# AdaLN block with Fourier, attention, memory, convolution, recurrence and routed experts

A Trainium2 kernel in raw Bass, and a series of changes to it. Each change is traced through the code, then its result is given.

The kernel traces one program in Python: its helpers append instructions to five engine queues, and `Engine.run` returns a (semaphore, tick) pair that later instructions pass to `wait` as a producer. Activations live in one 144 KB-per-partition arena cut by `region`, and `half` names the same bytes through separate float32r tensors for split-precision matmuls. Weight slabs of 8 KB are loaded by the SP queue into slots; `done` hands a slot back with its last reader, and `refill` queues the next load behind that reader. PSUM banks rotate through a pool in which each bank carries the ticks of its readers. The late branches (two recurrence directions, convolution, memory attention, output projections, routing) are Python generators advanced by `steps` or interleaved by `together`, and the experts run after them.

## The inputs

The reference program's inputs, by name, type and shape:

~~~text
x: float32 [1, 256, 1024]
c: float32 [1, 1024]
ctx: float32 [1, 256, 1024]
c_ctx: float32 [1024]
w_ada: float32 [1, 1024, 6144]
b_ada: float32 [1, 6144]
norm1_g: float32 [1, 1024]
norm2_g: float32 [1, 1024]
w_in: float32 [1, 1024, 2048]
q_norm_g: float32 [1, 64]
k_norm_g: float32 [1, 64]
rpb: float32 [1, 8, 15, 31]
w_branch_gate: float32 [1, 1024, 2048]
w_fourier_out: float32 [1, 512, 1024]
w_attn_out: float32 [1, 512, 1024]
w_out: float32 [1, 1024, 1024]
w_mlp1: float32 [1, 1024, 4096]
w_mlp2: float32 [1, 4096, 1024]
mem_2: float32 [1, 256, 1024]
norm_mix_g_2: float32 [1, 1024]
norm_mem_g_2: float32 [1, 1024]
w_in_2: float32 [1, 1024, 2560]
w_mk_2: float32 [1, 1024, 256]
w_mv_2: float32 [1, 1024, 256]
conv_w_2: float32 [1, 31, 384]
conv_b_2: float32 [1, 384]
conv_ln_g_2: float32 [1, 384]
conv_ln_b_2: float32 [1, 384]
shift_mu_2: float32 [1, 2, 1536]
decay_w0_2: float32 [1, 2, 384]
decay_up_2: float32 [1, 2, 64, 384]
iclr_a0_2: float32 [1, 2, 384]
iclr_up_2: float32 [1, 2, 64, 384]
gate_up_2: float32 [1, 128, 384]
k_k_2: float32 [1, 384]
k_a_2: float32 [1, 384]
r_k_2: float32 [1, 6, 64]
lnx_g_2: float32 [1, 384]
lnx_b_2: float32 [1, 384]
w_out_2: float32 [1, 1024, 1024]
norm_ffn_g_2: float32 [1, 1024]
w_router_2: float32 [1, 1024, 16]
w_e_gate_2: float32 [1, 16, 1024, 1024]
w_e_up_2: float32 [1, 16, 1024, 1024]
w_e_down_2: float32 [1, 16, 1024, 1024]
final_norm_g_2: float32 [1024]
~~~

## The kernel

This version passes the check below. Parts that the changes do not touch are left out, as marked.

~~~python
from collections import deque
from contextlib import ExitStack
import numpy as np
import concourse.bass as bass
from concourse import mybir
F32 = mybir.dt.float32
F32R = mybir.dt.float32r
U8 = mybir.dt.uint8
ALU = mybir.AluOpType
ACT = mybir.ActivationFunctionType
AX = mybir.AxisListType
DECAY = 0.606531
SLAB = 2048
PACK = [
    ("c2", 16), ("bada", 48), ("n1", 8), ("n2", 8), ("qg", 64), ("kg", 64), ("nmix", 8), ("nmem", 8),
    ("convw", 93), ("convb", 3), ("lng", 3), ("lnb", 3), ("smu", 24), ("dw0", 6), ("ia0", 6), ("kk", 3),
    ("ka", 3), ("rk", 3), ("nffn", 8), ("fing", 8), ("lnxg", 384), ("lnxb", 384), ("wr", 128),
    ("dup", 384), ("iup", 384), ("gup", 384),
]
CONST = [
    ("ident", 128), ("ones", 128), ("blk", 128), ("dftc", 256), ("dftn", 1024), ("cos", 128), ("sin", 128),
    ("amask", 64), ("iota", 32), ("ind2", 2),
]
LEVELS = 7
WIN2 = (5, 6, 8, 9, 4, 0, 7, 1, 2, 3)
def offsets(table):
    at, out = 0, {}
    for name, n in table:
        out[name] = (at, n)
        at += n
    return out, at
SLABS = [("ada", 24), ("win", 8), ("gate", 8), ("fo", 2), ("ao", 2), ("wo", 4), ("m1", 16), ("m2", 16),
         ("win2", 10), ("mk", 1), ("mv", 1), ("wo2", 4), ("gu", 128), ("ed", 64)]
HALVED = ("win", "gate", "fo", "ao", "wo", "m1", "m2", "win2")
def slab_order():
    order = [("ada", s) for s in range(8)]
    order += [("win", s) for s in (4, 5, 2, 3, 6, 7, 0, 1)]
    for s in range(8):
        order += [("gate", s), ("ada", 8 + 2 * s), ("ada", 9 + 2 * s)]
    order += [("fo", 0), ("fo", 1), ("ao", 0), ("ao", 1)]
    order += [("wo", s) for s in range(4)]
    order += [("mk", 0)] + [("m1", s) for s in range(16)] + [("m2", s) for s in range(16)] + [("mv", 0)]
# ... lines 43 to 50 left out
class Engine:
    def __init__(self, sem):
        self.queue, self.sem, self.tick, self.passed = [], sem, 0, {}
    def wait(self, producers):
        need, left = {}, [producers]
        while left:
            p = left.pop()
            if isinstance(p, tuple) and len(p) == 2 and isinstance(p[1], int):
                need[p[0]] = max(need.get(p[0], 0), p[1])
            elif p is not None:
                left.extend(p)
        for sem, value in need.items():
            if self.passed.get(sem, 0) < value:
                self.passed[sem] = value
                self.queue.append(lambda e, s=sem, v=value: e.wait_ge(s, v))
    def run(self, fn, *producers):
        self.wait(producers)
        self.tick += 1
        self.queue.append(lambda e, f=fn, s=self.sem: f(e).then_inc(s, 1))
        return (self.sem, self.tick)
    def quiet(self, fn, *producers):
        self.wait(producers)
        self.queue.append(fn)
    def load(self, out, src, sem, value, *producers):
        self.wait(producers)
        self.queue.append(lambda e: e.dma_start(out, src).then_inc(sem, 16))
        return (sem, value)
def build(nc, xT, cT, memT, pack, bias, const, masks, w, out):
    PO, PN = offsets(PACK)
    CO, CN = offsets(CONST)
    ctx = ExitStack()
    with ctx:
        def sb(name, shape, dt=F32):
            return ctx.enter_context(nc.sbuf_tensor(name, shape, dt))
        def sem(name):
            return ctx.enter_context(nc.semaphore(name))
        NRING = 5
        AR = 144 * 256
# ... lines 89 to 92 left out
        with ExitStack() as names:
            halved = [names.enter_context(nc.sbuf_tensor(f"half{i}", [128, SLAB], F32R))
# ... lines 95 to 97 left out
        banks = [ctx.enter_context(nc.psum_tensor(f"bank{i}", [128, 512], F32)) for i in range(8)]
        PE, AC, DV, PL, SP = (Engine(sem(n)) for n in ("s_pe", "s_act", "s_dve", "s_pool", "s_sp"))
        def pk(name):
            a, n = PO[name]
            return packt[:, a:a + n]
# ... lines 103 to 106 left out
        def tiny(n):
            a = small_at[0]
            small_at[0] += n
            assert small_at[0] <= 820
            return small[:, a:a + n]
        def region(kb, *dims):
            n = int(np.prod(dims))
            a = int(kb * 256)
            assert a + n <= AR, (kb, dims)
            v = arena[:, a:a + n]
            names = "abcd"[:len(dims)]
            if len(dims) > 1:
                v = v.rearrange(f"p ({' '.join(names)}) -> p {' '.join(names)}",
                                **{names[i]: dims[i] for i in range(len(dims))})
            return v
        MUL, ADD, SUB = ALU.mult, ALU.add, ALU.subtract
        ALL = slice(None)
# ... lines 124 to 126 left out
        def bank():
            i, readers = pool.popleft()
            return i, banks[i], readers
        def free(i, *readers):
            pool.append((i, list(readers)))
        slots = deque()
# ... lines 133 to 135 left out
        landed, extra = {}, []
        def refill():
            while slots and pending:
                place, s, used, readers = slots.popleft()
                name, n = pending.popleft()
                t = SP.load(place, w[name][n], s, 16 * (used + 1), readers)
                landed[(name, n)] = (place, t, s, used + 1)
        def add_slot(view, *readers):
            s = sem(f"s_x{len(extra)}")
            extra.append(s)
            slots.append((view, s, 0, list(readers)))
            return s
# ... lines 148 to 151 left out
        def done(name, n, reader):
            place, t, s, used = landed.pop((name, n))
            if (name, n) in halves and halves[(name, n)][0].offset not in stale:
                hi_free.append((halves[(name, n)][0], [reader]))
            for v, x in once:
                if s is x:
                    hi_free.append((v, [reader]))
                    return
            slots.append((place, s, used, [reader]))
            refill()
        hi_free, halves, stale = deque([(region(136, SLAB), [])]), {}, []
        once = [(v, add_slot(v)) for v in (region(120, SLAB), region(128, SLAB))]
        slots.rotate(2)
        to_cut = deque(x for x in slab_order() if x[0] in HALVED)
        def half(v):
            width = NRING * SLAB if v.name == "ring" else AR
            row, at = divmod(v.offset, width)
            assert v.ap[0][0] == width
            return bass.AP(halved[at // SLAB + (0 if v.name == "ring" else NRING)], row * SLAB + at % SLAB,
                           [(SLAB, v.ap[0][1])] + list(v.ap[1:]))
        def halve(hi, v, *producers, eng=None):
            a = act(half(hi), v, ACT.Copy, *producers)
            return [a, tt(eng or DV, half(v), v, half(hi).bitcast(F32), SUB, a)]
        def on_pool(x):
            return x == ("win", 4) or x[0] == "gate" or x[0] == "win2" and len(to_cut) % 2
        def cut():
            x = to_cut.popleft()
            v, readers = hi_free.popleft()
            place, t, _, _ = landed[x]
            halves[x] = (v, halve(v, place, t, readers, eng=PL if on_pool(x) else DV))
        def ahead():
            while hi_free and to_cut and to_cut[0] in landed:
                cut()
        def slab2(name, n, k):
            refill()
            if (name, n) not in halves:
                cut()
            ahead()
            hi, t = halves[(name, n)]
            return [half(v.rearrange("p (k n) -> p k n", k=k)) for v in (hi, landed[(name, n)][0])], t
        def three(pairs):
# ... lines 193 to 195 left out
        def mm(dst, pairs, *producers, each=()):
            PE.wait(producers)
            last = len(pairs) - 1
            for j, (l, r) in enumerate(pairs):
                if each and j % (len(pairs) // len(each)) == 0:
                    PE.wait(each[j // (len(pairs) // len(each))])
                f = lambda e, l=l, r=r, j=j: e.matmul(dst, l, r, start=(j == 0), stop=(j == last))
                if j < last:
                    PE.quiet(f)
                else:
                    t = PE.run(f)
            return t
        def quarters(b, left, wv, k, *producers):
            PE.wait(producers)
            for q in range(4):
                f = lambda e, q=q: e.matmul(b[32 * q:32 * q + 32, :], left[q], wv[:, q, :], start=(k == 0),
# ... lines 212 to 217 left out
        def turn(dst, src, *producers):
            return PE.run(lambda e: e.transpose(dst, src, ident), *producers)
        def act(dst, src, func, *producers, bias=0.0, scale=1.0, accum=None):
            if accum is None:
                return AC.run(lambda e: e.activation(dst, src, func, bias=bias, scale=scale), *producers)
            return AC.run(lambda e: e.activation(dst, src, func, bias=bias, scale=scale, accum_out=accum),
                          *producers)
        def copy(eng, dst, src, *producers):
            if eng is AC:
                return act(dst, src, ACT.Copy, *producers)
            return eng.run(lambda e: e.tensor_copy(dst, src), *producers)
        def tt(eng, dst, a, b, op, *producers):
            return eng.run(lambda e: e.tensor_tensor(dst, a, b, op), *producers)
        def ts(eng, dst, a, s1, s2, op0, op1, *producers):
            if op1 is None:
                return eng.run(lambda e: e.tensor_scalar(dst, a, s1, None, op0), *producers)
            return eng.run(lambda e: e.tensor_scalar(dst, a, s1, s2, op0, op1), *producers)
        def stt(dst, a, s, b, op0, op1, *producers):
            return DV.run(lambda e: e.scalar_tensor_tensor(dst, a, s, b, op0, op1), *producers)
        def rsq(dst, src, scale, eps, *producers):
            a = ts(DV, dst, src, scale, eps, ALU.mult, ALU.add, *producers)
            b = act(dst, dst, ACT.Sqrt, a)
            c = DV.run(lambda e: e.reciprocal(dst, dst), b)
            return a, c
        X = region(0, 8, 256)
        C = region(8, 8, 256)
        HX = region(16, 8, 512)
        TH = region(32, 16, 256)
        BI = region(48, 64, 64)
        V = region(64, 4, 512)
        QT = region(72, 4, 256)
        KT = region(76, 4, 512)
        QN = region(84, 4, 512)
        FT = region(92, 4, 256)
        O = region(92, 2, 512)
        YF = region(96, 4, 256)
        YA = region(100, 4, 256)
        P = region(104, 3, 512)
        PT = region(110, 3, 512)
        UC = region(104, 2, 4, 256)
        CQ = region(116, 2, 64)
        SQ = region(116.5, 2, 64)
        CK = region(117, 2, 64)
        SK = region(117.5, 2, 64)
        RS = region(118, 512)
        SQR = region(32, 8, 512)
        n0 = PO["nmix"][0]
        t_pack = AC.load(packt[:, 0:n0], pack[:, 0:n0], sem("s_pack"), 16)
        t_x = AC.load(X, xT, sem("s_x"), 16)
        t_id = AC.load(constt[:, 0:256], const[:, 0:256], sem("s_id"), 16)
        t_c = AC.load(C, cT, sem("s_c"), 16)
        refill()
        t_const = [t_id, (sem("s_const"), 16)]
        t_pack2 = (sem("s_pack2"), 16)
        cwide = region(100, 256)
        c2v = cwide.rearrange("p (k m) -> p k m", k=8)
        t_c2 = PL.run(lambda e: e.memset(cwide, 0.0))
        c2 = tiny(16)
        a = act(c2, pk("c2"), ACT.Tanh, t_pack, scale=0.5)
        a = ts(DV, c2, c2, 0.5, 0.5, MUL, ADD, a)
        t_c2 = tt(DV, c2v[:, :, 0:2], c2.rearrange("p (k b) -> p k b", k=8),
                  pk("c2").rearrange("p (k b) -> p k b", k=8), MUL, a, t_c2)
        mod = tiny(96).rearrange("p (m b) -> p m b", m=48)
        bada = pk("bada")
        MR0, MR = region(112, 512), region(118, 512)
        def ada(part, k0, n, b, readers):
            for k in range(k0, k0 + n):
                wv, t = slab("ada", 8 * part + k, 4)
                last = quarters(b, [c2v[:, k, :]] * 4, wv, k, t, t_c2, readers)
                done("ada", 8 * part + k, last)
            return last
        def ada_end(part, i, b, last, mr_free, MR=MR):
            e = copy(AC, MR, b[:, :], last, mr_free)
            free(i, e)
            i, b, rd = bank()
            for j in range(4):
                t = turn(b[:, j * 128:(j + 1) * 128], MR[:, j * 128:(j + 1) * 128], e, rd, t_id)
            m = tt(DV, mod[:, 16 * part:16 * part + 16, :].rearrange("p (q j) b -> p q j b", q=4),
                   b[:, :].rearrange("p (j q m) -> p q j m", j=4, q=4)[:, :, :, 0:2],
                   bada[:, 16 * part:16 * part + 16].rearrange("p (q j) -> p q j", q=4).unsqueeze(3)
                   .to_broadcast([128, 4, 4, 2]), ADD, t)
            free(i, m)
            return t, m
        ai, ab, ard = bank()
        def unit(v, at, eng, *producers):
            q = act(SQR[:, :, at], v, ACT.Square, *producers)
            bi, b, rd = bank()
            t = mm(b[:, 0:256], [(ones, SQR[:, k, at]) for k in range(8)], q, t_id, rd)
            fr, t = rsq(RS[:, at], b[:, 0:256], 1.0 / 1024, 1e-6, t)
            free(bi, fr)
            return tt(eng, HX[:, :, at], v, RS[:, at].unsqueeze(1).to_broadcast([128, 8, 256]), MUL, t)
        xn0 = unit(X, slice(0, 256), DV, t_x)
        ada(0, 0, 4, ab, ard)
        xn1 = unit(C, slice(256, 512), PL, t_c)
        last = ada(0, 4, 4, ab, ard)
        SP.load(constt[:, 256:CN], const[:, 256:CN], *t_const[1])
        cut()
        t_mr, t = ada_end(0, ai, ab, last, None, MR0)
        t_mr = [xn0, xn1]
        gs1 = tiny(16).rearrange("p (m b) -> p m b", m=8)
        t = stt(gs1, mod[:, 8:16, :], 1.0, pk("n1").unsqueeze(2).to_broadcast([128, 8, 2]), ADD, MUL, t)
        HXH = [C, region(48, 8, 256)]
        def hx(k, t0, t1):
            h = t0 // 256
            return half(HXH[h][:, k, t0 - 256 * h:t1 - 256 * h]), half(HX[:, k, t0:t1])
        t_hx, t_hc = [], []
        for k in range(8):
            x = HX[:, k, 0:256]
            a = act(half(HXH[0][:, k, :]), x, ACT.Identity, t, xn0, xn1, scale=gs1[:, k, 0:1], bias=mod[:, k, 0:1])
            b_ = ts(DV, x, x, gs1[:, k, 0:1], mod[:, k, 0:1], MUL, ADD, a)
            t_hx.append([a, tt(DV, half(x), x, half(HXH[0][:, k, :]).bitcast(F32), SUB, b_)])
        ahead()
        for k in range(8):
            x = HX[:, k, 256:512]
            a = act(half(HXH[1][:, k, :]), x, ACT.Identity, t, xn1, scale=gs1[:, k, 1:2], bias=mod[:, k, 1:2])
            b_ = ts(PL, x, x, gs1[:, k, 1:2], mod[:, k, 1:2], MUL, ADD, a)
            t_hc.append([a, tt(DV, half(x), x, half(HXH[1][:, k, :]).bitcast(F32), SUB, b_)])
        t_h = t_hx
        qg, kg = pk("qg"), pk("kg")
        def tables(g, dc, ds, scale):
            gg = tiny(64)
            a = ts(PL, gg, g, scale, 0.0, MUL, ADD, t_pack)
# ... lines 340 to 351 left out
        QNR = region(32, 6, 512)
# ... lines 353 to 448 left out
        YFH = region(84, 4, 256)
# ... lines 450 to 543 left out
        MEM = region(24, 8, 256)
# ... lines 545 to 548 left out
        YAH = region(88, 4, 256)
# ... lines 550 to 560 left out
        MG = C
        M2 = region(48, 4, 512)
        MGH = region(104, 8, 256)
# ... lines 564 to 589 left out
        class Norm:
            def __init__(self, src, sq):
                self.src, self.sq, self.k = src, sq, 0
                self.i, self.b, self.rd = bank()
            def square(self, k, *producers):
                return act(self.sq[:, k, :], self.src[:, k, :], ACT.Square, *producers)
            def add(self, t):
                k = self.k
                f = lambda e: e.matmul(self.b[:, 0:256], ones, self.sq[:, k, :], start=(k == 0), stop=(k == 7))
                self.t = PE.run(f, t, self.rd)
                self.k += 1
            def end(self, rs, *producers):
                fr, t = rsq(rs, self.b[:, 0:256], 1.0 / 1024, 1e-6, self.t, *producers)
                free(self.i, fr)
                return t
        def norm(src, producers, sq, rs, *sq_free):
            n = Norm(src, sq)
            for t in [n.square(k, producers[k], *sq_free) for k in range(8)]:
                n.add(t)
            return n.end(rs)
        SQM = region(56, 8, 256)
# ... lines 611 to 636 left out
        MF = region(104, LEVELS * 384 + 512)
# ... lines 638 to 640 left out
        H = region(16, 8, 256)
        HH = SQ2
# ... lines 643 to 651 left out
        KH = region(64, 2, 256)
        VH = region(66, 2, 256)
# ... lines 654 to 674 left out
        A = region(32, 32, 256)
        AH = region(68, 32, 256)
# ... lines 677 to 693 left out
        for s in range(16):
# ... lines 695 to 697 left out
            c = s // 2
            PE.wait([t, rd] + t_a[8 * (s % 2):8 * (s % 2) + 8])
            pairs = three((both(wv, ALL, k), [half(v[:, 16 * (s % 2) + k, :]) for v in (AH, A)]) for k in range(16))
            for k, (x, y) in enumerate(pairs):
# ... lines 702 to 727 left out
        MIX = region(8, 8, 256)
        PF = region(24, 12, 256)
        VAL = region(68, 3, 256)
        GA = region(80, 3, 256)
        RAW = region(83.5, 4, 258)
        P2 = region(96, 2, 512)
        PT2 = region(100, 2, 512)
        QH = region(104, 2, 256)
        O2S = region(133, 2, 256)
        CR = region(135, 256)
        U = region(136, 3, 288)
        CA = region(139.5, 3, 256)
        CM = region(142.5, 256)
        CSQ = region(10, 3, 256)
        KK = region(36, 3, 256)
        RRK = region(39, 3, 256)
        AA = region(42, 3, 256)
        LW = region(45, 3, 256)
        X1 = region(48, 3, 256)
        RHS = [region(51 + 1.5 * d, 384) for d in range(2)]
        KD = [region(54 + 3 * d, 3, 256) for d in range(2)]
        SA = [region(60 + 1.5 * d, 384) for d in range(2)]
        VV = [region(100 + 3 * d, 6, 128) for d in range(2)]
        KR = [region(106 + 12 * d, 6, 2, 128) for d in range(2)]
        BG = [region(112 + 12 * d, 6, 2, 128) for d in range(2)]
        VN = region(130, 2, 384)
        BGN = [region(16 + 3 * d, 2, 384) for d in range(2)]
        ST = [region((22, 42)[d], 3, 128) for d in range(2)]
        G = region(36, 2, 384)
        Y = region(45, 2, 384)
        XX = [region(64 + 18 * d, 6, 2, 128) for d in range(2)]
        LN = [region(70 + 18 * d, 6, 2, 128) for d in range(2)]
        MQ = [region(76 + 18 * d, 6, 2, 128) for d in range(2)]
# ... lines 761 to 776 left out
        win2_last = [None]
        def in_step(s):
            wv, t = slab2("win2", s, 8)
            i, b, rd = bank()
            o = []
            for j in range(2):
                last = mm(b[:, j * 256:(j + 1) * 256],
                          three((both(wv, ALL, k, slice(j * 128, (j + 1) * 128)), (half(HH[:, k, :]), half(H[:, k, :])))
                                for k in range(8)), t, rd, each=t_h)
            done("win2", s, last)
            win2_last[0] = last
            for j in range(2):
                c = 2 * s + j
                bv = b[:, j * 256:(j + 1) * 256]
                if c < 2:
                    t_q2[c] = copy(AC, QH[:, c, :], bv, last)
                    o.append(t_q2[c])
                elif c < 5:
                    t_val[c - 2] = copy(AC, VAL[:, c - 2, :], bv, last, t_mlp)
                    o.append(t_val[c - 2])
                elif c < 8:
                    t_ga[c - 5] = act(GA[:, c - 5, :], bv, ACT.Tanh, last, t_mlp, scale=0.5)
                    o.append(t_ga[c - 5])
                else:
                    c -= 8
                    r = RAW[:, c % 4, :]
                    e = copy(AC, r[:, 1:257], bv, last, raw_free[c % 4])
                    x = act(PF[:, c, :], bv, ACT.Copy, last, t_c0, t_mlp, scale=c0[:, c:c + 1])
                    o += [e, x]
                    x = stt(PF[:, c, :], r[:, 0:256], smu[:, 0, c:c + 1], PF[:, c, :], MUL, ADD, e, x, zz)
                    t_pf[c] = stt(PF[:, c, :], r[:, 2:258], smu[:, 1, c:c + 1], PF[:, c, :], MUL, ADD, x)
                    raw_free[c % 4] = t_pf[c]
            free(i, *o)
# ... lines 810 to 886 left out
        def values():
            for m in range(2):
                i, b, rd = bank()
                for c in range(3):
                    t = turn(b[:, c * 128:(c + 1) * 128], PF[:, 6 + c, m * 128:(m + 1) * 128], t_pf[6 + c], rd)
                e = copy(AC, VN[:, m, :], b[:, 0:384], t)
                free(i, e)
                t_vn.append(e)
# ... lines 895 to 909 left out
        def decays(d):
# ... lines 911 to 947 left out
            yield
        def bg_rows(d):
            o = []
            for y in range(2):
                i, b, rd = bank()
                for c in range(3):
                    t = turn(b[:, c * 128:(c + 1) * 128], BG[d][:, 2 * c + d, y, :], t_bg[d], rd)
                e = copy(AC, BGN[d][:, y, :], b[:, 0:384], t, win2_last[0])
                free(i, e)
                o.append(e)
            t_bgn[d] = o
        cw = pk("convw").rearrange("p (c k) -> p c k", c=3)
        t_cv = [None] * 3
        t_u3, t_conv = [], []
        def conv_start():
            z = [PL.run(lambda e: e.memset(U[:, :, 0:15], 0.0), win2_last[0]),
                 PL.run(lambda e: e.memset(U[:, :, 271:288], 0.0), win2_last[0])]
            a = ts(PL, GA, GA, 0.5, 0.5, MUL, ADD, t_ga)
            a = tt(PL, U[:, :, 15:271], VAL, GA, MUL, a, t_val, z)
            t_u3.append(a)
            yield
            for c in range(3):
                t_cv[c] = ts(DV, CA[:, c, :], U[:, c, 0:256], cw[:, c, 0:1], pk("convb")[:, c:c + 1], MUL, ADD, a)
            yield
        def conv_rest():
            for k in range(1, 31):
                for c in range(3):
                    t_cv[c] = stt(CA[:, c, :], U[:, c, k:k + 256], cw[:, c, k:k + 1], CA[:, c, :], MUL, ADD, t_cv[c])
                yield
            i, b, rd = bank()
            t = mm(b[:, 0:256], [(ones, CA[:, c, :]) for c in range(3)], t_cv, rd)
            yield
            a = ts(DV, CM, b[:, 0:256], 1.0 / 384, None, MUL, None, t)
            free(i, a)
            a = tt(DV, CA, CA, CM.unsqueeze(1).to_broadcast([128, 3, 256]), SUB, a)
            s = act(CSQ, CA, ACT.Square, a)
            yield
            i, b, rd = bank()
            t = mm(b[:, 0:256], [(ones, CSQ[:, c, :]) for c in range(3)], s, rd)
            fr, r = rsq(CR, b[:, 0:256], 1.0 / 384, 1e-5, t)
            free(i, fr)
            yield
            a = tt(DV, CA, CA, CR.unsqueeze(1).to_broadcast([128, 3, 256]), MUL, r)
            z = [ts(DV, CA[:, c, :], CA[:, c, :], pk("lng")[:, c:c + 1], pk("lnb")[:, c:c + 1], MUL, ADD, a)
                 for c in range(3)]
            a = act(CSQ, CA, ACT.Tanh, z, scale=0.5)
            a = ts(PL, CSQ, CSQ, 0.5, 0.5, MUL, ADD, a)
            t_conv.append(tt(PL, MIX[:, 2:5, :], CA, CSQ, MUL, a))
            yield
        bon = tiny(12).rearrange("p (m h) -> p m h", m=2)
        t_bon, t_g, t_bp = [], [], []
        def bonus():
            a = tt(PL, KD[0], KD[0], KD[1], ADD, t_kd, t_bg)
            t_rrk.extend(ts(PL, RRK[:, c, :], PF[:, c, :], pk("rk")[:, c:c + 1], 0.0, MUL, ADD, t_pf[c])
                         for c in range(3))
            t_bp.append(tt(PL, KD[0], KD[0], RRK, MUL, a, t_rrk))
            yield
            for m in range(2):
                i, b, rd = bank()
                t = mm(b[:, 0:384], [(PF[:, 11, m * 128:(m + 1) * 128], pk("gup"))], t_sg, rd)
                e = copy(AC, G[:, m, :], b[:, 0:384], t, t_kr, t_bg)
                free(i, e)
                t_g.append(e)
                yield
            i, b, rd = bank()
            for m in range(2):
                for c in range(3):
                    t = mm(b[:, m * 6 + 2 * c:m * 6 + 2 * c + 2], [(KD[0][:, c, m * 128:(m + 1) * 128], cn("ind2"))],
                           t_bp, rd)
            t_bon.append(copy(DV, bon, b[:, 0:12].rearrange("p (m h) -> p m h", m=2), t))
            free(i, t_bon[0])
            yield
# ... lines 1020 to 1024 left out
        y_done = [None, None]
        def zero(d):
            t_zero[d] = [PL.run(lambda e: e.memset(LN[d], 0.0), t_u3, t_mem2, t_pf, win2_last[0]),
                         PL.run(lambda e: e.memset(MQ[d], 0.0))]
        def batch(d, m, second):
            x_, l_, q_ = XX[d], LN[d], MQ[d]
            init = DV.run(lambda e: e.tensor_copy(x_.rearrange("p u a t -> p (u a) t"),
# ... lines 1032 to 1151 left out
        t_mix = [None, None]
        def group_norm(m):
            y = Y[:, m, :]
            tmp = region(39 + 1.5 * m, 384)
            yv = y.rearrange("p (h d) -> p h d", h=6)
            tv = tmp.rearrange("p (h d) -> p h d", h=6)
            mu, rs = gst[:, m, 0, :], gst[:, m, 1, :]
            def wide(v):
                return v.unsqueeze(2).to_broadcast([128, 6, 64])
            a = DV.run(lambda e: e.tensor_reduce(mu, yv, AX.X, ADD), y_done[m])
            a = ts(DV, mu, mu, 1.0 / 64, None, MUL, None, a)
            a = tt(DV, yv, yv, wide(mu), SUB, a)
            s = act(tmp, y, ACT.Square, a, t_bp)
            yield
            s = DV.run(lambda e: e.tensor_reduce(rs, tv, AX.X, ADD), s)
            _, r = rsq(rs, rs, 1.0 / 64, 64e-5, s)
            vn = VN[:, m, :]
            vb = tt(PL, vn.rearrange("p (h d) -> p h d", h=6), vn.rearrange("p (h d) -> p h d", h=6), wide(bon[:, m, :]),
                    MUL, t_bon, t_vn, set_free)
            vb = tt(PL, vn, vn, pk("lnxb"), ADD, vb)
            vb = tt(PL, vn, vn, G[:, m, :], MUL, vb, t_g)
            gg = tt(PL, G[:, m, :], G[:, m, :], pk("lnxg"), MUL, vb)
            yield
            a = tt(DV, yv, yv, wide(rs), MUL, r)
            a = tt(DV, y, y, G[:, m, :], MUL, a, gg)
            a = tt(DV, y, y, vn, ADD, a, vb)
            yield
            i, b, rd = bank()
            for c in range(3):
                t = turn(b[:, c * 128:(c + 1) * 128], y[:, c * 128:(c + 1) * 128], a, rd)
            e = copy(AC, MIX[:, 5:8, m * 128:(m + 1) * 128], b[:, 0:384].rearrange("p (c t) -> p c t", c=3), t)
            free(i, e)
            t_mix[m] = e
            yield
        t_xa = [None] * 8
        t_x3 = [[None] * 8, [None] * 8]
        def wo2(k, c):
            place, t = slab("wo2", k // 2, 2)
            return place[:, k % 2, c * 128:(c + 1) * 128]
        def out_first():
            for c in range(8):
                i, b, rd = bank()
                t = mm(b[:, 0:256], [(wo2(k, c), MIX[:, k, :]) for k in range(5)],
                       [slab("wo2", n, 2)[1] for n in range(3)], rd, t_mem2, t_conv)
                t_xa[c] = tt(DV, X[:, c, :], b[:, 0:256], X[:, c, :], ADD, t)
                free(i, t_xa[c])
                yield
            done("wo2", 0, t)
            done("wo2", 1, t)
        def out_rest(m):
            at = slice(m * 128, (m + 1) * 128)
            for s in range(4):
                i, b, rd = bank()
                for j in range(2):
                    t = mm(b[:, j * 128:(j + 1) * 128], [(wo2(k, 2 * s + j), MIX[:, k, at]) for k in range(5, 8)],
                           t_mix[m], slab("wo2", 3, 2)[1], rd)
                xs = X[:, 2 * s:2 * s + 2, at]
                e = tt(DV, xs, b[:, 0:256].rearrange("p (j t) -> p j t", j=2), xs, ADD, t, t_xa[2 * s:2 * s + 2])
                free(i, e)
                t_x3[m][2 * s] = t_x3[m][2 * s + 1] = e
                yield
            if m == 0:
                done("wo2", 2, t)
                done("wo2", 3, t)
                add_slot(region(8, SLAB), t)
                refill()
        XNH = region(24, 2, 1024)
        XNL = region(16, 2, 1024)
        SCR = region(133, 512)
        wr = pk("wr").rearrange("p (k e) -> p k e", k=8)
        t_wr = tt(PL, wr, wr, pk("nffn").unsqueeze(2).to_broadcast([128, 8, 16]), MUL, t_pack2)
        aff = tiny(32).rearrange("p (m e) -> p m e", m=2)
        rst = tiny(12).rearrange("p (a m) -> p a m", a=6)
        t_aff, t_xn, scr_last = [None] * 2, [], [None]
        def route(m):
            at = slice(m * 128, (m + 1) * 128)
            got = [bank() for _ in range(2)]
            i2, raw, rd2 = bank()
            for k in range(8):
                _, b, rd = got[k // 4]
                t = turn(b[:, (k % 4) * 128:(k % 4 + 1) * 128], X[:, k, at], t_x3[m][k], rd)
            t2 = mm(raw[:, 0:16], [(X[:, k, at], wr[:, k, :]) for k in range(8)], t_wr, rd2)
            v = lambda n: rst[:, n, m:m + 1]
            s = []
            for h in range(2):
                s.append(act(SCR, got[h][1][:, :], ACT.Square, t, t_mem2, scr_last, accum=v(h)))
                scr_last[0] = s[-1]
            a = tt(DV, v(0), v(0), v(1), ADD, s)
            _, r = rsq(v(0), v(0), 1.0 / 1024, 1e-6, a)
            x = DV.run(lambda e: e.tensor_reduce(v(2), raw[:, 0:16], AX.X, ALU.max, negate=True), t2)
            x = tt(DV, v(2), v(2), v(0), MUL, x, r)
            yield
            x = act(aff[:, m, :], raw[:, 0:16], ACT.Exp, x, scale=v(0), bias=v(2), accum=v(3))
            free(i2, x)
            x = DV.run(lambda e: e.reciprocal(v(4), v(3)), x)
            t_aff[m] = ts(DV, aff[:, m, :], aff[:, m, :], v(4), None, MUL, None, x)
            yield
            for h in range(2):
                i, b, _ = got[h]
                f = slice(h * 512, (h + 1) * 512)
                e = act(half(XNH[:, m, f]), b[:, :], ACT.Copy, r, scale=v(0))
                l = stt(half(XNL[:, m, f]), b[:, :], v(0), half(XNH[:, m, f]).bitcast(F32), MUL, SUB, e)
                free(i, l)
                t_xn.append(l)
            yield
        def release(d, *kb):
            for x in kb:
                add_slot(region(x, SLAB), set_free[d])
            refill()
            return
            yield
        def conv_slot():
            add_slot(region(136, SLAB), t_conv)
            refill()
            return
            yield
        def after(*gens):
            for g in gens:
                yield from g
        def steps(g, n):
            for _ in range(n):
                next(g)
        def rest(n):
            for _ in range(n):
                yield
        def together(*gens):
            live = list(gens)
            while live:
                for g in list(live):
                    try:
                        next(g)
                    except StopIteration:
                        live.remove(g)
        kk_, d0, d1, mem, cv = keys(), decays(0), decays(1), mem_attention(), conv_start()
        in_step(5)
        in_step(6)
        steps(kk_, 1)
        in_step(8)
        steps(kk_, 1)
        in_step(9)
        steps(kk_, 1)
        in_step(4)
        steps(d0, 1)
        in_step(0)
        steps(d0, 2)
        steps(mem, 1)
        in_step(7)
        steps(d0, 1)
        steps(mem, 1)
        steps(d1, 1)
        in_step(1)
        steps(mem, 1)
        steps(d1, 1)
        values()
        in_step(2)
        steps(mem, 1)
        steps(d1, 1)
        in_step(3)
        steps(mem, 1)
        bg_rows(0)
        steps(cv, 1)
        steps(mem, 1)
        steps(d1, 1)
        steps(mem, 1)
        zero(0)
        bg_rows(1)
        zero(1)
        steps(cv, 1)
        together(after(batch(0, 0, False), batch(0, 1, True), release(0, 64, 72, 106), group_norm(1), out_rest(1), route(1)),
                 after(rest(3), batch(1, 1, False), batch(1, 0, True), release(1, 114, 122), group_norm(0), out_rest(0), route(0)),
                 after(conv_rest(), conv_slot(), out_first()), after(rest(8), bonus()))
        XE = region(32, 8, 512)
        OH = region(48, 2, 512)
        GG = region(52, 2, 512)
        GT = region(56, 4, 256)
        W0, W1, W2 = region(60, 256), region(61, 256), region(62, 256)
        RS4 = region(135, 256)
        W3 = region(63, 256)
        t_w3 = PL.run(lambda e: e.memset(W3, 1.0), t_mix)
        i, b, rd = bank()
# ... lines 1332 to 1356 left out
        for m in range(2):
            t_gg.append(tt(PL, GG[:, m, :].rearrange("p (e s) -> p e s", e=16),
                           half(OH[:, m, :]).bitcast(F32).rearrange("p (e s) -> p e s", e=16),
                           aff[:, m, :].unsqueeze(2).to_broadcast([128, 16, 32]), MUL, t_oh[m], t_aff))
        t_xe = [None] * 2
        def gather(g):
            o = []
            at = slice(g * 256, (g + 1) * 256)
            for h in range(4):
                i, b, rd = bank()
                for j in range(2):
                    f = slice((2 * h + j) * 128, (2 * h + j + 1) * 128)
                    t = mm(b[:, j * 256:(j + 1) * 256],
                           [(half(v[:, m, f]), half(OH[:, m, at])) for m in range(2) for v in (XNH, XNL)],
                           t_oh, t_xn, rd)
                o.append(tt(DV, XE[:, 2 * h:2 * h + 2, at], b[:, :].rearrange("p (j s) -> p j s", j=2),
                            pk("nffn")[:, 2 * h:2 * h + 2].unsqueeze(2).to_broadcast([128, 2, 256]), MUL, t))
                free(i, o[-1])
            t_xe[g] = o
        HID = region(82, 8, 4, 64)
        TMP = region(90, 2, 4, 64)
        GU = region(92, 2, 512)
        YE = region(96, 2, 1024)
        t_gt = []
        hid, hid_free, gu_free = {}, {}, {}
        ye_free = [None, None]
        def gate_up(e):
            i, b, rd = bank()
            for k in range(8):
                wv, t = slab("gu", 8 * e + k, 4)
                last = quarters(b, [XE[:, k, e * 32:(e + 1) * 32]] * 4, wv, k, t, t_xe[e // 8], rd)
                done("gu", 8 * e + k, last)
            return i, b, last
        def hidden(e, i, b, last):
            gu, tm = GU[:, e % 2, :], TMP[:, e % 2, :, :]
            x = copy(AC, gu, b[:, :], last, gu_free.get(e - 2))
            free(i, x)
            i, b, rd = bank()
            for c in range(4):
                t = turn(b[:, c * 128:(c + 1) * 128], gu[:, c * 128:(c + 1) * 128], x, rd)
            gu_free[e] = t
            bv = b[:, :].rearrange("p (c n) -> p c n", c=4)
            a = act(tm, bv[:, :, 0:64], ACT.Tanh, t, hid.get(e - 2), scale=0.5)
            a = ts(DV, tm, tm, 0.5, 0.5, MUL, ADD, a)
            a = tt(DV, tm, bv[:, :, 0:64], tm, MUL, a)
            hid[e] = tt(DV, HID[:, e % 8, :, :], bv[:, :, 64:128], tm, MUL, a, hid_free.get(e - 8))
            free(i, hid[e])
        t_x4 = t_x3[0]
        def down(g, fh):
            es_ = range(4 * g, 4 * g + 4)
            i, b, rd = bank()
            for k in range(8):
                wv, t = slab("ed", 16 * g + 8 * fh + k, 4)
                last = quarters(b, [HID[:, e % 8, k % 4, 32 * (k // 4):32 * (k // 4) + 32] for e in es_], wv, k,
                                t, [hid[e] for e in es_], rd)
                done("ed", 16 * g + 8 * fh + k, last)
            x = copy(AC, YE[:, g % 2, fh * 512:(fh + 1) * 512], b[:, :], last, ye_free[g % 2])
            free(i, x)
            if fh:
                for e in es_:
                    hid_free[e] = last
            return x
        def combine(g, fh, ev):
            for c2_ in (2 * fh, 2 * fh + 1):
                i, b, rd = bank()
                for j in range(2):
                    c = 2 * c2_ + j
                    t = mm(b[:, j * 256:(j + 1) * 256], [(YE[:, g % 2, c * 128:(c + 1) * 128], GT[:, g, :])],
                           ev, t_gt, rd)
                xs = X[:, 2 * c2_:2 * c2_ + 2, :]
                e = tt(DV, xs, b[:, :].rearrange("p (j t) -> p j t", j=2), xs, ADD, t, t_x3)
                free(i, e)
                t_x4[2 * c2_] = t_x4[2 * c2_ + 1] = e
            if fh:
                ye_free[g % 2] = t
        prev = None
        gather(0)
        for e in range(17):
            if e < 16:
                now = gate_up(e)
            if prev:
                hidden(e - 1, *prev)
            prev = now
            if e == 1:
                gather(1)
            if e == 0:
                for g2 in range(2):
                    i, b, rd = bank()
                    for j in range(2):
                        for m in range(2):
                            g = 2 * g2 + j
                            t = turn(b[:, (2 * j + m) * 128:(2 * j + m + 1) * 128], GG[:, m, g * 128:(g + 1) * 128],
                                     t_gg, rd)
                    x = copy(AC, GT[:, 2 * g2:2 * g2 + 2, :], b[:, :].rearrange("p (j t) -> p j t", j=2), t)
                    free(i, x)
                    t_gt.append(x)
            if e and e % 4 == 0:
                if e == 16:
                    nx, sq, xg = Norm(X, region(24, 8, 256)), [], []
                    OUT = region(16, 8, 256)
                for fh in range(2):
                    ev = down(e // 4 - 1, fh)
                    if e == 16 and fh:
                        for t in sq:
                            nx.add(t)
                    combine(e // 4 - 1, fh, ev)
                    if e == 16:
                        c = 4 * fh
                        sq = [nx.square(k, t_x4[k]) for k in range(c, c + 4)]
                        xg += [act(OUT[:, k, :], X[:, k, :], ACT.Copy, t_x4[k], scale=pk("fing")[:, k:k + 1])
                               for k in range(c, c + 4)]
        for t in sq:
            nx.add(t)
        t_r = nx.end(RS4)
        s_out = sem("s_out")
        for q, eng, k0, k1 in ((SP, DV, 0, 3), (AC, PL, 6, 8), (SP, DV, 3, 6)):
            v = OUT[:, k0:k1, :]
            o = tt(eng, v, v, RS4.unsqueeze(1).to_broadcast([128, k1 - k0, 256]), MUL, t_r, xg)
            q.load(out[:, k0:k1, :], v, s_out, 16, o)
        SP.wait([(s_out, 48)])
        assert not pending and not landed
        block = ctx.enter_context(nc.Block())
        @block.tensor
        def _(e):
            for f in PE.queue:
                f(e)
        @block.scalar
        def _(e):
            for f in AC.queue:
# ... lines 1486 to 1498 left out
def shape_constants():
# ... lines 1500 to 1517 left out
    o["iota"] = np.tile(np.arange(1, 33), (128, 1))
# ... lines 1519 to 1528 left out
def kernel(**inputs):
# ... lines 1530 to 1581 left out
    t = {n: nc.dram_tensor(n, v.shape, mybir.dt.from_np(v.dtype), kind="ExternalInput").ap() for n, v in arrays.items()}
    out = nc.dram_tensor("out", (128, 8, 256), F32, kind="ExternalOutput").ap()
# ... lines 1584 to 1588 left out
~~~

## The check

Each version is built for the chip and then run in the instruction-level simulator with its race detector on. The run must end, and the outputs must be finite and agree with the reference within bounds. A version can fail by a data race (a PSUM bank conflict among them), a semaphore race, a deadlock, NaN or inf, wrong values, a read of memory that it has not written, or a refusal by the build. The simulator fills memory that was never written with NaN and refuses most reads of bytes that still belong to an earlier tile.

## Change 1, to the kernel above

~~~diff
--- before.py
+++ after.py
@@ -312,8 +312,7 @@
         last = ada(0, 4, 4, ab, ard)
         SP.load(constt[:, 256:CN], const[:, 256:CN], *t_const[1])
         cut()
-        t_mr, t = ada_end(0, ai, ab, last, None, MR0)
-        t_mr = [xn0, xn1]
+        t_mr, t = ada_end(0, ai, ab, last, [xn0, xn1])
         gs1 = tiny(16).rearrange("p (m b) -> p m b", m=8)
         t = stt(gs1, mod[:, 8:16, :], 1.0, pk("n1").unsqueeze(2).to_broadcast([128, 8, 2]), ADD, MUL, t)
         HXH = [C, region(48, 8, 256)]
~~~

The first ada_end call now stages its row in MR, which shares region 118 with RS, instead of in MR0, and t_mr becomes the transpose tick it returns. Two things are to be checked: whether the copy into MR waits for both xn0 and xn1, the readers of RS, and whether the new t_mr still protects region 118 for every later user that waits on it.

`unit` writes `RS[:, at]` through `rsq` and returns the tick of the multiply that reads it: `xn0` on the Vector engine for columns 0–255, `xn1` on GPSIMD for columns 256–511. `MR` is `region(118, 512)`, the same 512 columns. `e = copy(AC, MR, b[:, :], last, mr_free)` now gets `[xn0, xn1]`, and `Engine.wait` flattens the list into a wait for each semaphore. Both multiplies are queued earlier, and the `Sqrt` steps they depend on stand ahead of the copy on the ScalarE queue. The copy therefore follows both readers, and its wait can be met.

The four `turn` calls that read MR wait on `e`, and the returned `t` is the tick of the fourth. The Trainium skill's page "TensorE: Matmul & The Clock Gate" states that matmuls complete in program order, so this tick covers all four reads. It also lies behind `e`, which lies behind `xn0` and `xn1`. A later user that waits on `t_mr` follows every reader of the row and of RS.

Verdict: it passes the check.

Result: the version passed the check.

## Change 2, to the kernel above

~~~diff
--- before.py
+++ after.py
@@ -22,7 +22,7 @@
     ("amask", 64), ("iota", 32), ("ind2", 2),
 ]
 LEVELS = 7
-WIN2 = (5, 6, 8, 9, 4, 0, 7, 1, 2, 3)
+WIN2 = (5, 6, 8, 9, 0, 4, 7, 1, 2, 3)
 def offsets(table):
     at, out = 0, {}
     for name, n in table:
@@ -173,7 +173,7 @@
             a = act(half(hi), v, ACT.Copy, *producers)
             return [a, tt(eng or DV, half(v), v, half(hi).bitcast(F32), SUB, a)]
         def on_pool(x):
-            return x == ("win", 4) or x[0] == "gate" or x[0] == "win2" and len(to_cut) % 2
+            return x == ("win", 4) or x[0] in ("gate", "fo") or x[0] == "win2" and len(to_cut) % 2
         def cut():
             x = to_cut.popleft()
             v, readers = hi_free.popleft()
@@ -962,8 +962,8 @@
         def conv_start():
             z = [PL.run(lambda e: e.memset(U[:, :, 0:15], 0.0), win2_last[0]),
                  PL.run(lambda e: e.memset(U[:, :, 271:288], 0.0), win2_last[0])]
-            a = ts(PL, GA, GA, 0.5, 0.5, MUL, ADD, t_ga)
-            a = tt(PL, U[:, :, 15:271], VAL, GA, MUL, a, t_val, z)
+            a = ts(DV, GA, GA, 0.5, 0.5, MUL, ADD, t_ga)
+            a = tt(DV, U[:, :, 15:271], VAL, GA, MUL, a, t_val, z)
             t_u3.append(a)
             yield
             for c in range(3):
@@ -1249,7 +1249,7 @@
             for h in range(2):
                 i, b, _ = got[h]
                 f = slice(h * 512, (h + 1) * 512)
-                e = act(half(XNH[:, m, f]), b[:, :], ACT.Copy, r, scale=v(0))
+                e = act(half(XNH[:, m, f]), b[:, :], ACT.Copy, r, set_free[0], scale=v(0))
                 l = stt(half(XNL[:, m, f]), b[:, :], v(0), half(XNH[:, m, f]).bitcast(F32), MUL, SUB, e)
                 free(i, l)
                 t_xn.append(l)
@@ -1257,6 +1257,11 @@
         def release(d, *kb):
             for x in kb:
                 add_slot(region(x, SLAB), set_free[d])
+            refill()
+            return
+            yield
+        def spare():
+            add_slot(region(24, SLAB), t_bp, t_rrk, t_g, t_kd, t_kr, t_vn)
             refill()
             return
             yield
@@ -1290,36 +1295,38 @@
         steps(kk_, 1)
         in_step(9)
         steps(kk_, 1)
+        in_step(0)
+        steps(d0, 1)
+        steps(mem, 1)
         in_step(4)
         steps(d0, 1)
-        in_step(0)
-        steps(d0, 2)
         steps(mem, 1)
         in_step(7)
-        steps(d0, 1)
+        steps(d0, 2)
+        steps(d1, 1)
         steps(mem, 1)
-        steps(d1, 1)
         in_step(1)
-        steps(mem, 1)
         steps(d1, 1)
         values()
+        steps(mem, 1)
         in_step(2)
-        steps(mem, 1)
-        steps(d1, 1)
-        in_step(3)
-        steps(mem, 1)
-        bg_rows(0)
-        steps(cv, 1)
-        steps(mem, 1)
         steps(d1, 1)
         steps(mem, 1)
+        in_step(3)
+        steps(cv, 1)
+        steps(mem, 2)
         zero(0)
-        bg_rows(1)
-        zero(1)
-        steps(cv, 1)
-        together(after(batch(0, 0, False), batch(0, 1, True), release(0, 64, 72, 106), group_norm(1), out_rest(1), route(1)),
-                 after(rest(3), batch(1, 1, False), batch(1, 0, True), release(1, 114, 122), group_norm(0), out_rest(0), route(0)),
-                 after(conv_rest(), conv_slot(), out_first()), after(rest(8), bonus()))
+        steps(d1, 1)
+        def prepare():
+            zero(1)
+            steps(cv, 1)
+            bg_rows(0)
+            yield
+            bg_rows(1)
+            yield
+        together(after(batch(0, 0, False), batch(0, 1, True), release(0, 16, 106), group_norm(1), out_rest(1), route(1)),
+                 after(rest(0), prepare(), batch(1, 1, False), batch(1, 0, True), release(1, 114, 122, 82, 90), group_norm(0), out_rest(0), route(0)),
+                 after(rest(2), conv_rest(), conv_slot(), rest(1), out_first()), after(rest(8), bonus(), spare()))
         XE = region(32, 8, 512)
         OH = region(48, 2, 512)
         GG = region(52, 2, 512)
@@ -1373,10 +1380,10 @@
                             pk("nffn")[:, 2 * h:2 * h + 2].unsqueeze(2).to_broadcast([128, 2, 256]), MUL, t))
                 free(i, o[-1])
             t_xe[g] = o
-        HID = region(82, 8, 4, 64)
-        TMP = region(90, 2, 4, 64)
-        GU = region(92, 2, 512)
-        YE = region(96, 2, 1024)
+        HID = region(64, 8, 4, 64)
+        TMP = region(80, 2, 4, 64)
+        GU = region(98, 2, 512)
+        YE = region(72, 2, 1024)
         t_gt = []
         hid, hid_free, gu_free = {}, {}, {}
         ye_free = [None, None]
@@ -1434,11 +1441,11 @@
         for e in range(17):
             if e < 16:
                 now = gate_up(e)
+            if e == 0:
+                gather(1)
             if prev:
                 hidden(e - 1, *prev)
             prev = now
-            if e == 1:
-                gather(1)
             if e == 0:
                 for g2 in range(2):
                     i, b, rd = bank()
@@ -1452,8 +1459,8 @@
                     t_gt.append(x)
             if e and e % 4 == 0:
                 if e == 16:
-                    nx, sq, xg = Norm(X, region(24, 8, 256)), [], []
-                    OUT = region(16, 8, 256)
+                    nx, sq, xg = Norm(X, region(32, 8, 256)), [], []
+                    OUT = region(40, 8, 256)
                 for fh in range(2):
                     ev = down(e // 4 - 1, fh)
                     if e == 16 and fh:
~~~

The change reorders the in_step schedule, moves both bg_rows calls into prepare(), relocates HID, TMP, GU, YE and OUT, and adds slab slots at regions 16 and 24. Two things are to be checked: whether bg_rows(0) sets t_bgn[0] before batch(0, 0, False) needs it, and whether the slots added by release(0, 16, 106) and spare() stay clear of XNL and XNH until gather has read them.

`rest(0)` yields nothing, so `prepare()` starts in the first round of `together`. Before its first `yield` it calls `bg_rows(0)`, which sets `t_bgn[0]` just after `batch(0, 0, False)` has reached its own first yield. `in_step(3)` is traced before `together`, so `win2_last[0]` covers the last matmul on H. The second place does not depend on this.

`XNH` stays `region(24, 2, 1024)`: 2048 columns, 24–32 KB, half8 through `half`. `spare()` adds `region(24, SLAB)`, the same 2048 columns, and `refill()` pairs it with a pending slab; 192 gu and ed slabs are used only after `together`. That load waits on `t_bp, t_rrk, t_g, t_kd, t_kr, t_vn`.

`route` writes the same bytes with `act(half(XNH[:, m, f]), b[:, :], ACT.Copy, r, set_free[0], scale=v(0))`. Neither wait list names the other, so the weight DMA and the copy are unordered, and one destroys the other's data. `XNL` overlaps the slot at 16 likewise, but `l` waits on `e`, so `XNH` is met first.

Verdict: it fails with a data race.

Result: the version failed with a data race.

~~~text
RaceCondition: Single-core race (core 0)
WRITE(half8) without proper synchronization with prior op WRITE(arena) that updates s_x2 to 16, but this WRITE only waited on s_x2 >= 0. The prior op is SDMA packets on HWDGE queue of SP (qSPDynamicHW) engines 0,1,2,3,4,5,6,7,8,9,10,11,12,13,14,15 (#102 on engine 0).
Prior Instruction I-9392 :  SP DMACopy wait:S[s_pool]>=96 out=[dt.float32@arena_set+6144:[[36864, 128], [1, 2048]]] in=[dt.float32@w_gu_set+262144:[[2048, 128], [1, 2048]]] queue=qSPDynamicHW mode=Copy oob_is_err=True cce_op=AluOpType.bypass single_packet=False ant_dge_precooked=True  update:S[s_x2]+=16
[cut]
~~~

## Change 3, to the kernel above

~~~diff
--- before.py
+++ after.py
@@ -178,7 +178,7 @@
             x = to_cut.popleft()
             v, readers = hi_free.popleft()
             place, t, _, _ = landed[x]
-            halves[x] = (v, halve(v, place, t, readers, eng=PL if on_pool(x) else DV))
+            halves[x] = (v, halve(v, place, t, readers, eng=PL if x[0] == "win2" and len(to_cut) % 2 else DV))
         def ahead():
             while hi_free and to_cut and to_cut[0] in landed:
                 cut()
~~~

In cut(), the subtraction that forms the low half of win slab 4 and of the gate slabs moves from GPSIMD to the Vector engine; win2 slabs keep their alternation. Two things are to be checked: whether the subtraction and slab2's consumers still wait on the right ticks in halves, and whether the Vector queue's new order leaves every wait satisfiable by work queued earlier.

`halve` queues `a = act(half(hi), v, ACT.Copy, *producers)` and then the subtraction, whose only producer is `a`. `a` waits on the slab's load tick `t` and on the `readers` of the high-half buffer. The subtraction therefore follows the landed load and ScalarE's read of the slab before it overwrites the slab through `half(v)`. `run` returns the tick of whichever engine issued it, so the list in `halves[x]` now holds an s_act tick and an s_dve tick. `slab2` returns that list as `t`, and a consumer waiting on it waits for both halves.

On the Vector queue each moved subtraction adds one wait, on `a`, queued immediately before on ScalarE. `a` names a load that `refill` had already queued when it filled `landed`, and readers that `done` had already received as ticks. Neither is work still to be queued, so no circle can form through the moved instruction. The `win2` test is evaluated after `to_cut.popleft()` exactly as inside `on_pool`, so its alternation is the same. GPSIMD merely has fewer entries.

Verdict: it passes the check.

Result: the version passed the check.

## Change 4, on top of change 1

~~~diff
--- before.py
+++ after.py
@@ -172,13 +172,11 @@
         def halve(hi, v, *producers, eng=None):
             a = act(half(hi), v, ACT.Copy, *producers)
             return [a, tt(eng or DV, half(v), v, half(hi).bitcast(F32), SUB, a)]
-        def on_pool(x):
-            return x == ("win", 4) or x[0] == "gate" or x[0] == "win2" and len(to_cut) % 2
         def cut():
             x = to_cut.popleft()
             v, readers = hi_free.popleft()
             place, t, _, _ = landed[x]
-            halves[x] = (v, halve(v, place, t, readers, eng=PL if on_pool(x) else DV))
+            halves[x] = (v, halve(v, place, t, readers, eng=PL if x[0] == "win2" and len(to_cut) % 2 else DV))
         def ahead():
             while hi_free and to_cut and to_cut[0] in landed:
                 cut()
@@ -279,14 +277,14 @@
                   pk("c2").rearrange("p (k b) -> p k b", k=8), MUL, a, t_c2)
         mod = tiny(96).rearrange("p (m b) -> p m b", m=48)
         bada = pk("bada")
-        MR0, MR = region(112, 512), region(118, 512)
+        MR = region(118, 512)
         def ada(part, k0, n, b, readers):
             for k in range(k0, k0 + n):
                 wv, t = slab("ada", 8 * part + k, 4)
                 last = quarters(b, [c2v[:, k, :]] * 4, wv, k, t, t_c2, readers)
                 done("ada", 8 * part + k, last)
             return last
-        def ada_end(part, i, b, last, mr_free, MR=MR):
+        def ada_end(part, i, b, last, mr_free):
             e = copy(AC, MR, b[:, :], last, mr_free)
             free(i, e)
             i, b, rd = bank()
@@ -298,17 +296,16 @@
                    .to_broadcast([128, 4, 4, 2]), ADD, t)
             free(i, m)
             return t, m
+        sa = act(SQR[:, :, 0:256], X, ACT.Square, t_x)
+        sc = act(SQR[:, :, 256:512], C, ACT.Square, t_c)
         ai, ab, ard = bank()
-        def unit(v, at, eng, *producers):
-            q = act(SQR[:, :, at], v, ACT.Square, *producers)
-            bi, b, rd = bank()
-            t = mm(b[:, 0:256], [(ones, SQR[:, k, at]) for k in range(8)], q, t_id, rd)
-            fr, t = rsq(RS[:, at], b[:, 0:256], 1.0 / 1024, 1e-6, t)
-            free(bi, fr)
-            return tt(eng, HX[:, :, at], v, RS[:, at].unsqueeze(1).to_broadcast([128, 8, 256]), MUL, t)
-        xn0 = unit(X, slice(0, 256), DV, t_x)
         ada(0, 0, 4, ab, ard)
-        xn1 = unit(C, slice(256, 512), PL, t_c)
+        bi, b, rd = bank()
+        t = mm(b[:, :], [(ones, SQR[:, k, :]) for k in range(8)], sa, sc, t_id, rd)
+        fr, t_rs = rsq(RS, b[:, :], 1.0 / 1024, 1e-6, t)
+        free(bi, fr)
+        xn0 = tt(DV, HX[:, :, 0:256], X, RS[:, 0:256].unsqueeze(1).to_broadcast([128, 8, 256]), MUL, t_rs, t_x)
+        xn1 = tt(DV, HX[:, :, 256:512], C, RS[:, 256:512].unsqueeze(1).to_broadcast([128, 8, 256]), MUL, t_rs, t_c)
         last = ada(0, 4, 4, ab, ard)
         SP.load(constt[:, 256:CN], const[:, 256:CN], *t_const[1])
         cut()
@@ -1451,28 +1448,20 @@
                     t_gt.append(x)
             if e and e % 4 == 0:
                 if e == 16:
-                    nx, sq, xg = Norm(X, region(24, 8, 256)), [], []
-                    OUT = region(16, 8, 256)
+                    nx, sq = Norm(X, region(24, 8, 256)), []
                 for fh in range(2):
-                    ev = down(e // 4 - 1, fh)
-                    if e == 16 and fh:
-                        for t in sq:
-                            nx.add(t)
-                    combine(e // 4 - 1, fh, ev)
+                    combine(e // 4 - 1, fh, down(e // 4 - 1, fh))
                     if e == 16:
-                        c = 4 * fh
-                        sq = [nx.square(k, t_x4[k]) for k in range(c, c + 4)]
-                        xg += [act(OUT[:, k, :], X[:, k, :], ACT.Copy, t_x4[k], scale=pk("fing")[:, k:k + 1])
-                               for k in range(c, c + 4)]
+                        sq += [nx.square(c, t_x4[c]) for c in range(4 * fh, 4 * fh + 4)]
         for t in sq:
             nx.add(t)
         t_r = nx.end(RS4)
+        OUT = region(16, 8, 256)
         s_out = sem("s_out")
-        for q, eng, k0, k1 in ((SP, DV, 0, 3), (AC, PL, 6, 8), (SP, DV, 3, 6)):
-            v = OUT[:, k0:k1, :]
-            o = tt(eng, v, v, RS4.unsqueeze(1).to_broadcast([128, k1 - k0, 256]), MUL, t_r, xg)
-            q.load(out[:, k0:k1, :], v, s_out, 16, o)
-        SP.wait([(s_out, 48)])
+        for h in range(2):
+            o = [stt(OUT[:, k, :], X[:, k, :], pk("fing")[:, k:k + 1], RS4, MUL, MUL, t_r) for k in range(4 * h, 4 * h + 4)]
+            SP.load(out[:, 4 * h:4 * h + 4, :], OUT[:, 4 * h:4 * h + 4, :], s_out, 16, o)
+        SP.wait([(s_out, 32)])
         assert not pending and not landed
         block = ctx.enter_context(nc.Block())
         @block.tensor
~~~

The change merges the X and C norms into one 512-column sum, moves non-win2 cuts and xn1 to the Vector engine, and writes OUT through stt with two stores. Two things are to be checked: whether RS is complete before xn0 and xn1 read it and unwritten until both finish, and whether each OUT store follows all its stt writes, with s_out reaching exactly 32.

`sa` and `sc` square X and C into the two 256-column halves of SQR, and the eight-step `mm` waits on both. Its 512 fp32 columns fill one 2 KiB bank. `rsq(RS, b[:, :], ...)` chains scale, `Sqrt` and `reciprocal`, and `t_rs` is the reciprocal's tick. `xn0` and `xn1` both wait on `t_rs`, so all of RS is finished when they read it. The copy into `MR`, the same region 118, is handed `[xn0, xn1]`, as in the version it starts from, so it follows both readers. The moved cuts still wait on `a` and put their own tick in `halves`.

All eight `nx.add` calls run before `nx.end`, with k = 0 starting and k = 7 stopping the sum. Each group of four `stt` writes waits on `t_r`, and `o` holds all four ticks, which `SP.load` waits on before its `dma_start`. OUT at 16–24 KB is clear of X at 0–8 and RS4 at 135. Two stores of 16 bring s_out to 32, the value in `SP.wait([(s_out, 32)])`, so both have fully landed.

Verdict: it passes the check.

Result: the version passed the check.
